# A change to a kernel

A Trainium2 kernel in raw Bass. Each change is traced through the code before it is run; then its result is given, and at the end why.

## The inputs

From the reference program:

~~~python
D_MODEL = 1024
BATCH = 1
SEQ = 512
DEPTH = 2
HEAD_DIM = 64
A_HEADS = 8
A_KV_HEADS = 2
B_HEADS = 8
B_KV_HEADS = 2
IDX_HEADS = 8
IDX_DIM = 64
WINDOW = 128
BLOCK = 128
TOPK_MAX = 256
ROPE_THETA = 10000.0
D_FF = ((-(-8 * D_MODEL // 3)) + 255) // 256 * 256
ALPHA = (2.0 * DEPTH) ** 0.25
BETA = (8.0 * DEPTH) ** -0.25
A_Q = A_HEADS * HEAD_DIM
A_KV = A_KV_HEADS * HEAD_DIM
B_Q = B_HEADS * HEAD_DIM
B_KV = B_KV_HEADS * HEAD_DIM
I_Q = IDX_HEADS * IDX_DIM
I_K = IDX_DIM
I_W = IDX_HEADS
_PIECES = [A_Q, A_KV, A_KV, B_Q, B_KV, B_KV, I_Q, I_K]
SPLITS = [int(v) for v in np.cumsum(_PIECES)]
D_IN = SPLITS[-1] + I_W
kernel_name = "hybrid_swa_sink_dsa_deepnorm_adaln"
_drawn_inputs = setup_inputs
def setup_inputs(seed: int = 0) -> dict:
    key = jax.random.key(seed)
    ks = jax.random.split(key, 20)
    f32 = jnp.float32
    nrm = lambda k, shape, s: jax.random.normal(k, shape, f32) * s
    x = nrm(ks[0], (BATCH, SEQ, D_MODEL), 1.0)
    c = nrm(ks[1], (BATCH, D_MODEL), 1.0)
    offset = jax.random.randint(ks[2], (BATCH, 1), 0, 1024, dtype=jnp.int32)
    positions = offset + jnp.arange(SEQ, dtype=jnp.int32)[None, :]
    w_ada = nrm(ks[3], (DEPTH, D_MODEL, 6 * D_MODEL), 0.5 * D_MODEL ** -0.5)
    b_ada = nrm(ks[4], (DEPTH, 6 * D_MODEL), 0.01)
    col_scale = np.ones((D_IN,), np.float32)
    col_scale[SPLITS[1]:SPLITS[2]] = BETA
    col_scale[SPLITS[4]:SPLITS[5]] = BETA
    w_in = nrm(ks[5], (DEPTH, D_MODEL, D_IN), D_MODEL ** -0.5) * jnp.asarray(col_scale)
    attn_sinks = nrm(ks[6], (DEPTH, A_HEADS), 1.0)
    g_a = 1.0 + nrm(ks[7], (DEPTH, A_Q), 0.02)
    g_b = 1.0 + nrm(ks[8], (DEPTH, B_Q), 0.02)
    w_o = nrm(ks[9], (DEPTH, A_Q + B_Q, D_MODEL), BETA * (A_Q + B_Q) ** -0.5)
    ln1_g = 1.0 + nrm(ks[10], (DEPTH, D_MODEL), 0.02)
    ln1_b = nrm(ks[11], (DEPTH, D_MODEL), 0.02)
    w_gate = nrm(ks[12], (DEPTH, D_MODEL, D_FF), D_MODEL ** -0.5)
    w_up = nrm(ks[13], (DEPTH, D_MODEL, D_FF), D_MODEL ** -0.5)
    w_down = nrm(ks[14], (DEPTH, D_FF, D_MODEL), BETA * D_FF ** -0.5)
    ln2_g = 1.0 + nrm(ks[15], (DEPTH, D_MODEL), 0.02)
    ln2_b = nrm(ks[16], (DEPTH, D_MODEL), 0.02)
    return {"x": x, "c": c, "positions": positions, "w_ada": w_ada, "b_ada": b_ada,
            "w_in": w_in, "attn_sinks": attn_sinks, "g_a": g_a, "g_b": g_b, "w_o": w_o,
            "ln1_g": ln1_g, "ln1_b": ln1_b, "w_gate": w_gate, "w_up": w_up, "w_down": w_down,
            "ln2_g": ln2_g, "ln2_b": ln2_b}
def setup_inputs(seed=0):
    import zlib
    import numpy as np
    out = dict(_drawn_inputs(seed))
    spreads = {}
    factors = {'attn_sinks': 4.013, 'g_a': 6.032, 'g_b': 5.72}
    for name, (base, spread) in spreads.items():
        noise = np.random.default_rng([zlib.crc32(name.encode()), seed]).standard_normal(out[name].shape)
        drawn = base * np.exp(spread * noise) if base else spread * noise
        out[name] = __import__('jax').numpy.asarray(drawn.astype(out[name].dtype))
    for name, factor in factors.items():
        out[name] = (out[name] * factor).astype(out[name].dtype)
    return out
~~~

## The kernel

This version passes the check below. Parts that the changes do not touch are left out, as marked.

~~~python
from contextlib import ExitStack
import numpy as np
import concourse.bass as bass
from concourse import mybir
F32 = mybir.dt.float32
F32R = mybir.dt.float32r
I32 = mybir.dt.int32
ALU = mybir.AluOpType
ACT = mybir.ActivationFunctionType
P = 128
D_MODEL, SEQ, DEPTH = 1024, 512, 2
HD = 64
HEADS = 8
KV_HEADS = 2
PAIRS = HEADS // KV_HEADS
TOPK = min(256, SEQ // 4)
D_FF = ((-(-8 * D_MODEL // 3)) + 255) // 256 * 256
ALPHA = (2.0 * DEPTH) ** 0.25
LN_EPS, RMS_EPS = 1e-5, 1e-6
ROPE_THETA = 10000.0
T = SEQ // P
KD = D_MODEL // P
HALF = D_MODEL // 2
FC = D_FF // P
FG = (12, FC - 12)
PW = 1024
CW = (512, 328, 512, 256, 512)
CK = (2, 2, 2, 4, 2)
CP = tuple(KD // k for k in CK)
C0P = tuple(sum(CP[:c]) for c in range(5))
WO_P = sum(CP)
GU_P = (WO_P + 8, WO_P + 8 + 2 * FG[0] + FG[0])
DN_P = (GU_P[0] + 2 * FG[0], GU_P[1] + 2 * FG[1])
NP = DN_P[1] + FG[1]
RING = 4
assert NP % RING == 0 and NP == 92 and D_MODEL == 1024 and SEQ == 512
PHASES = [(C0P[c], CP[c]) for c in range(5)] + [(WO_P, 4), (WO_P + 4, 4)]
# ... lines 38 to 40 left out
BANKS = {0: 0, 1: 4, 2: 0, 3: 0, WO0: 0, WO1: 4, DN00: 0, DN01: 4, DN10: 4, DN11: 0}
GU_BANK = (4, 0)
UNITS = [("A", t) for t in range(T)] + [("B", 0), ("B", 1), ("B", 3), ("B", 2)]
IDX_TILES = (3, 2, 1)
WO0_ORDER = (0, 3, 1, 2)
SC_AT = (None, 0, 256, 640)
SC_W = 1152
P_RING = 4
QB_BANK = 5
QB_FREE = 40
PT_RING = 4
DVE_HEADS = (3, 7)
LAG_T, LAG_V = 3, 5
LAG_NORM, LAG_ROOT, LAG_SCALE, LAG_Y, LAG_SPLIT = 6, 7, 8, 11, 12
QB_STEPS = tuple(1 + 7 * n // 3 for n in range(T * CP[4]))
ROPE_AT = tuple(QB_STEPS[CP[4] * t + CP[4] - 1] + 2 for t in range(T))
QB_AT = tuple(r + 3 for r in ROPE_AT)
ASIDE_AT = tuple(range(42, 58, 2))
WO_AT = (42, 47, 52, 57)
MASKS_AT = 40
EARLY_ROUNDS = 3
SH1, SC1, GT1, SH2, SC2, GT2 = range(6)
TAKEN = -3.3e38
CUT = -3.1e38
NEG = -1.0e38
def keys_of(unit):
    kind, t = unit
    lo = max(t - 1, 0) * P if kind == "A" else 0
    return lo, (t + 1) * P
def build_trunk(nc, x, c_col, positions, inv_freq, weights, w_ada, b_ada, ln_col, ln_row, sinks, g_col, out):
    with ExitStack() as ctx:
        def sb(name, shape, dt=F32, on=ctx):
            return on.enter_context(nc.sbuf_tensor(name, shape, dt))
        def sem(name):
            return ctx.enter_context(nc.semaphore(name))
        bank = [ctx.enter_context(nc.psum_tensor(f"bank{i}", [P, 512], F32)) for i in range(8)]
# ... lines 77 to 80 left out
        hT_hi = sb("hT_hi", [P, KD, SEQ], F32R)
        hT_lo = sb("hT_lo", [P, KD, SEQ], F32R)
        scratch = sb("scratch", [P, PW])
        ada_w = sb("ada_w", [P, RING, PW])
        ada_acc = sb("ada_acc", [P, 2, PW])
        gt_row = sb("gt_row", [P, D_MODEL])
        g_row = sb("g_row", [P, D_MODEL])
        b_row = sb("b_row", [P, D_MODEL])
        ident = sb("ident", [P, P])
        ones = sb("ones", [P, P])
        band = sb("band", [P, 2 * P])
        cos_t = sb("cos_t", [P, T, HD])
        sin_t = sb("sin_t", [P, T, HD])
        cc = sb("cc", [P, 2, KD])
        modb = sb("modb", [P, 6 * DEPTH, KD])
# ... lines 96 to 103 left out
        rs_out = sb("rs_out", [P, 32])
        minus_half = sb("minus_half", [P, 1])
        mean_sq = sb("mean_sq", [P, 2, 1])
        rowsum = sb("rowsum", [P, 2, HEADS])
        nmax = sb("nmax", [P, 2, HEADS])
        es = sb("es", [P, 2, HEADS])
        recip = sb("recip", [P, 2, HEADS])
        top8 = sb("top8", [P, T, 8])
        with ExitStack() as att:
            pq = sb("pq", [P, 2, T, 512], on=att)
            pk = sb("pk", [P, T, 256], on=att)
            v_b = sb("v_b", [P, T, P + HD], on=att)
            v_a = sb("v_a", [P, T, P + HD], on=att)
            wi = sb("wi", [P, T, HEADS], on=att)
            qT = sb("qT", [P, 2, PAIRS, SEQ], on=att)
            kT = sb("kT", [P, 3, SEQ], on=att)
            scores = sb("scores", [P, SC_W], on=att)
            pT = sb("pT", [P, PT_RING, 512], on=att)
            y = sb("y", [P, 2, 512], on=att)
        rel = pq[:, 0]
        prob = pq[:, 1]
        angles = pq[:, 1, 0:2]
        with ExitStack() as ffn:
            gu_hi = sb("gu_hi", [P, FG[0], SEQ], F32R, on=ffn)
            gu_lo = sb("gu_lo", [P, FG[0], SEQ], F32R, on=ffn)
            silu_g = sb("silu_g", [P, 2, SEQ], on=ffn)
            gu = sb("gu", [P, 2, SEQ], on=ffn)
            ztmp = sb("ztmp", [P, HALF], on=ffn)
        raw_in = [sem(f"raw_in{i}") for i in range(RING)]
        ada_first_in = [sem(f"ada_first_in{i}") for i in range(RING)]
        ada_in = [sem(f"ada_in{i}") for i in range(RING)]
        x_in = [sem(f"x_in{i}") for i in range(T)]
        small_in = sem("small_in")
        row_in = sem("row_in")
        c_in = sem("c_in")
        out_ready = sem("out_ready")
        out_done = sem("out_done")
        consts = sem("consts")
        pool_step = sem("pool_step")
        hi_ready = sem("hi_ready")
        lo_ready = sem("lo_ready")
        piece_used = sem("piece_used")
        tile_done = sem("tile_done")
        x_transposed = sem("x_transposed")
        coef_ready = sem("coef_ready")
        h_scaled_dve = sem("h_scaled_dve")
        h_scaled_act = sem("h_scaled_act")
        h_hi = sem("h_hi")
        h_lo = sem("h_lo")
        proj_evac = sem("proj_evac")
        y_normed = sem("y_normed")
        y_squared = sem("y_squared")
        roped = sem("roped")
        rotated = sem("rotated")
        tables_ready = sem("tables_ready")
        qk_transposed = sem("qk_transposed")
        qk_ready = sem("qk_ready")
        idx_scored = sem("idx_scored")
        relu_done = sem("relu_done")
        idx_acc = sem("idx_acc")
        scored = sem("scored")
        masked = sem("masked")
        probs = sem("probs")
        sink_diff = sem("sink_diff")
        sink_exp = sem("sink_exp")
        p_transposed = sem("p_transposed")
# ... lines 170 to 194 left out
        def converted(l, p):
            return l * NP + p + 1
        def used(l, p):
            return RING + l * NP + p + 1
        def gained(p):
            l, j = p // NP, (p % NP - WO_P) % 4
            return [(slice(kk * 512, (kk + 1) * 512), gcol[:, l, j // 2, (2 * j + kk) % 4:(2 * j + kk) % 4 + 1])
                    for kk in range(2)]
        def slot(l, p):
            return (l * NP + p) % RING
        def place(q, t):
            return WO0_ORDER.index(t) if q == WO0 else t
        def wait_phase(eng, l, q, t):
            if place(q, t) < T - 1:
                eng.wait_ge(tile_done, l * 33 + 3 * q + place(q, t) + 1)
            else:
                eng.wait_ge(piece_used, used(l, PHASES[q][0] + PHASES[q][1] - 1))
        def dve_chunks(stage, t):
            return 0 if stage > 0 and t < 2 else 4
        def scaled_dve(stage, t):
            return t + 1 if stage == 0 else T + 2 * (stage - 1) + max(t - 1, 0)
        def at_tile(stage, t):
            return T * stage + t + 1
        def at_chunk(l, c, t):
            return 20 * l + 4 * c + t + 1
        def at_head(l, u, h):
            return 64 * l + 8 * u + h + 1
        def at_unit(l, u):
            return 8 * l + u + 1
        def at_z(l, q, t):
            return 24 * l + 4 * (q - WO0) + t + 1
        def rs_index(l, r):
            return 16 * l + r
        def qk_bank(c, t):
            return 2 if c == 4 else 4 + t
        def gu_before(l, g):
            return l * FC + g * FG[0]
        def s_bank(n):
            return bank[3 + n % 2] if n < QB_FREE else bank[(QB_BANK, 3, 4)[(n - QB_FREE) % 3]]
        def on_dve(u, h):
            return u >= 4 and h in DVE_HEADS
        dve_heads = 4 * len(DVE_HEADS)
        def wait_pT(eng, l, u, h):
            flat = [(a, b) for a in range(8) for b in range(HEADS) if (a, b) <= (u, h)]
            n_dve = sum(on_dve(a, b) for a, b in flat)
            if on_dve(u, h):
                eng.wait_ge(pT_dve, l * dve_heads + n_dve)
            else:
                eng.wait_ge(pT_act, l * (64 - dve_heads) + len(flat) - n_dve)
        def back(u, h, n):
            i = 8 * u + h - n
            return None if i < 0 else (i // 8, i % 8)
        def rope_views(c, t):
            heads = (8, 4, 8, 2, 8)[c]
            v = pk[:, t, 0:heads * HD] if c in (1, 3) else pq[:, (c // 2) % 2, t, :]
            return heads, [a.rearrange("p (h d) -> p h d", h=heads)
                           for a in (v, scratch[:, 0:heads * HD], scratch[:, 512:512 + heads * HD])]
        def rotate(engine, c, t):
            heads, (v, a, b) = rope_views(c, t)
            n = HD // 2
            def over_heads(table, d0, d1):
                return table[:, t, d0:d1].unsqueeze(1).to_broadcast([P, heads, d1 - d0])
            engine.tensor_tensor(b[:, :, 0:n], v[:, :, n:HD], over_heads(sin_t, 0, n), ALU.mult)
            engine.tensor_tensor(b[:, :, n:HD], v[:, :, 0:n], over_heads(sin_t, n, HD), ALU.mult)
            return engine.tensor_tensor(a, v, over_heads(cos_t, 0, HD), ALU.mult)
        def rotate_sum(engine, c, t):
            _, (v, a, b) = rope_views(c, t)
            return engine.tensor_tensor(v, a, b, ALU.add)
# ... lines 263 to 284 left out
        def _(pool):
            fetched = [2 * KD]
            def ada_fetch(upto):
                while fetched[0] < upto:
                    n = fetched[0]
                    if n >= RING:
                        pool.wait_ge(ada_used, n - RING + 1)
                    pool.dma_start(ada_w[:, n % RING, :], w_ada[n // KD, n % KD]).then_inc(ada_in[n % RING], 16)
                    fetched[0] += 1
            def rsqrt(l, r):
                n = rs_index(l, r)
                pool.wait_ge(rs_asked, n + 1)
                nc.gpsimd.tensor_tensor(rs_out[:, n:n + 1], rs_in[:, n:n + 1], minus_half[:], ALU.pow)\
                    .then_inc(rs_done, 1)
            def rope(l, c, t):
                pool.wait_ge(proj_evac, at_chunk(l, c, t))
                if at_chunk(l, c, t) > 1:
                    pool.wait_ge(roped, at_chunk(l, c, t) - 1)
                rotate(nc.gpsimd, c, t).then_inc(rotated, 1)
                pool.wait_ge(rotated, 2 * T * l + T * (c // 4) + t + 1)
                rotate_sum(nc.gpsimd, c, t).then_inc(roped, 1)
            def ln_rows(stage):
                if stage > 1:
                    pool.wait_ge(affine_done, at_tile(stage - 2, T - 1))
                pool.dma_start(g_row[:], ln_row[stage - 1, 0:1, :].to_broadcast([P, D_MODEL])).then_inc(row_in, 16)
                pool.dma_start(b_row[:], ln_row[stage - 1, 1:2, :].to_broadcast([P, D_MODEL])).then_inc(row_in, 16)
            nc.gpsimd.memset(minus_half[:], -0.5).then_inc(pool_step, 1)
            nc.gpsimd.memset(ident[:], 0.0).then_inc(pool_step, 1)
            nc.gpsimd.memset(band[:], 0.0).then_inc(pool_step, 1)
            nc.gpsimd.memset(ones[:], 1.0).then_inc(consts, 1)
            pool.wait_ge(pool_step, 3)
            nc.gpsimd.affine_select(out=ident[:], in_=ident[:], compare_op=ALU.not_equal, fill=1.0, base=0,
                                    pattern=[[-1, P]], channel_multiplier=1).then_inc(consts, 1)
            nc.gpsimd.affine_select(out=band[:, 0:P], in_=band[:, 0:P], compare_op=ALU.is_ge, fill=NEG, base=-1,
                                    pattern=[[1, P]], channel_multiplier=-1).then_inc(consts, 1)
            nc.gpsimd.affine_select(out=band[:, P:2 * P], in_=band[:, P:2 * P], compare_op=ALU.is_ge, fill=NEG,
                                    base=0, pattern=[[-1, P]], channel_multiplier=1).then_inc(consts, 1)
            for l in range(DEPTH):
                if l == 0:
                    ada_fetch(2 * KD + 4 + RING)
                    pool.wait_ge(tables_ready, 1)
                for t in range(T):
                    rope(l, 0, t)
                    if l == 0:
                        ada_fetch(3 * KD + t + 1)
                if l == 0:
                    ada_fetch(4 * KD + RING)
                for i in range(64 + LAG_ROOT):
                    if i in ASIDE_AT and l == 0:
                        ada_fetch(4 * KD + RING + ASIDE_AT.index(i) + 1)
                    if i in ROPE_AT:
                        rope(l, 4, ROPE_AT.index(i))
                    if (i - LAG_ROOT) % 8 == 7 and i > LAG_ROOT:
                        rsqrt(l, (i - LAG_ROOT) // 8)
                ln_rows(2 * l + 1)
                for t in range(T):
                    rsqrt(l, 8 + t)
                if l == 0:
                    base = 5 * KD + RING
                    with pool.Fori(0, FG[0] // 2) as i:
                        for j in range(KD):
                            pool.wait_ge(ada_used, i * KD + (base + j - RING + 1))
                            pool.dma_start(ada_w[:, j % RING, :], w_ada[i + (base + j) // KD, (base + j) % KD])\
                                .then_inc(ada_in[j % RING], 16)
                    fetched[0] = base + KD * FG[0] // 2
# ... lines 350 to 354 left out
        def _(pe):
            nc.tensor.sem_inc(piece_used, RING)
            def wait_piece(l, p):
                pe.wait_ge(hi_ready, converted(l, p))
                pe.wait_ge(lo_ready, converted(l, p))
            def split_product(dst, a_hi, a_lo, b_hi, b_lo, first, last):
                pe.matmul(dst, a_hi, b_hi, start=first, stop=False)
                pe.matmul(dst, a_hi, b_lo, start=False, stop=False)
                return pe.matmul(dst, a_lo, b_hi, start=False, stop=last)
            def transpose_x(stage, t, b0):
                if stage == 0:
# ... lines 366 to 376 left out
            def reduce_mod(g, b):
                if g == 0:
                    pe.wait_ge(consts, 4)
                pe.wait_ge(ada_used, (g + 1) * KD)
                for k in range(KD):
                    m = pe.matmul(bank[b][:, k:k + 1], ada_acc[:, g % 2, k * P:(k + 1) * P], ones[:, 0:1],
                                  start=True, stop=True)
                m.then_inc(mod_reduced, 1)
            def spread_gate(l, which, b):
                pe.wait_ge(gt_diag, 2 * l + which + 1)
                for half in range(2):
                    m = pe.matmul(bank[b + half][:], ones[:], scratch[:, half * 512:(half + 1) * 512],
                                  start=True, stop=True)
                m.then_inc(gt_spread, 1)
# ... lines 391 to 451 left out
            def project(l, c, j0, j1):
                def wait_tile(t):
                    if c == 1:
                        pe.wait_ge(h_scaled_dve, scaled_dve(2 * l, T - 1))
                        pe.wait_ge(h_scaled_act, at_tile(2 * l, T - 1))
                    else:
                        pe.wait_ge(proj_evac, at_chunk(l, (None, None, 0, 2, 3)[c], t))
                accumulate(l, c, j0, j1, hT_hi, hT_lo, CK[c], CW[c], wait_tile)
            def wait_bank2(l, before):
                kind, n = before
                if kind == "y":
                    pe.wait_ge(yT_hi, at_unit(l, n))
                    pe.wait_ge(yT_lo, at_unit(l, n))
                elif kind == "qb":
                    pe.wait_ge(qk_ready, at_chunk(l, 4, n))
                else:
                    pe.wait_ge(proj_evac, at_chunk(l, 3, T - 1))
            def transpose_qk(l, c, t, before=None):
                pe.wait_ge(roped, at_chunk(l, c, t))
                if c == 0:
                    pe.wait_ge(proj_evac, at_chunk(l, 1, t))
                elif c == 2:
                    pe.wait_ge(relu_done, 24 * (l + 1))
                elif c < 4:
                    pe.wait_ge(qk_ready, at_chunk(l, c - 1, t))
                else:
                    wait_bank2(l, before)
                for j in range((4, 2, 4, 1, 4)[c]):
                    src = pk[:, t, j * P:(j + 1) * P] if c in (1, 3) else pq[:, (c // 2) % 2, t, j * P:(j + 1) * P]
                    m = pe.transpose(bank[qk_bank(c, t)][:, j * P:(j + 1) * P], src, ident[:])
                m.then_inc(qk_transposed, 1)
            def index_scores(l):
                for i, t in enumerate(IDX_TILES):
                    for h in range(HEADS):
                        n = 24 * l + 8 * i + h
                        if i == 0 and h < 4:
                            pe.wait_ge(qk_ready, at_chunk(l, 1, T - 1))
                        else:
                            pe.wait_ge(relu_done, n - 3)
                        g = 64 * (h % 2)
                        pe.matmul(bank[4 + h % 4][:, 0:(t + 1) * P], qT[g:g + HD, 0, h // 2, t * P:(t + 1) * P],
                                  kT[g:g + HD, 0, 0:(t + 1) * P], start=True, stop=True).then_inc(idx_scored, 1)
            def head_scores(l, u, h):
                kind, t = UNITS[u]
                lo, hi = keys_of(UNITS[u])
                n = 8 * u + h
                if n < 2:
                    pe.wait_ge(qk_ready, at_chunk(l, 3, T - 1))
                    pe.wait_ge(proj_evac, at_chunk(l, 3, T - 1))
                else:
                    pe.wait_ge(masked, at_head(l, u, h) - (2 if n < QB_FREE else 3))
                if n == QB_FREE:
                    pe.wait_ge(proj_evac, at_chunk(l, 4, T - 1))
                if kind == "B" and h == 0:
                    pe.wait_ge(qk_ready, at_chunk(l, 4, t))
                g = 64 * (h % 2)
                q, k = (1, 2) if kind == "A" else (0, 1)
                pe.matmul(s_bank(n)[:, 0:hi - lo], qT[g:g + HD, q, h // 2, t * P:(t + 1) * P],
                          kT[g:g + HD, k, lo:hi], start=True, stop=True).then_inc(scored, 1)
            def transpose_p(l, u, h):
                lo, hi = keys_of(UNITS[u])
                pe.wait_ge(probs, at_head(l, u, h))
                if l == 0 and (u, h) < (0, 2):
                    pe.wait_ge(mod_taken, 4)
                if before := back(u, h, 2):
                    wait_pT(pe, l, *before)
                n = 8 * u + h
                for b in range((hi - lo) // P):
                    m = pe.transpose(bank[6 + h % 2][:, b * P:(b + 1) * P],
                                     prob[:, n % P_RING, b * P:(b + 1) * P], ident[:])
                m.then_inc(p_transposed, 1)
            def head_values(l, u, h):
                kind, t = UNITS[u]
                lo, hi = keys_of(UNITS[u])
                wait_pT(pe, l, u, h)
                if h == 0:
                    if u >= 2:
                        pe.wait_ge(y_ready, at_unit(l, u - 2))
                    else:
                        pe.wait_ge(proj_evac, at_chunk(l, 3, T - 1))
                v = v_a if kind == "A" else v_b
                g = 64 * (h % 2)
                nb = (hi - lo) // P
                w = P if h < HEADS - 1 else HD
                for b in range(nb):
                    m = pe.matmul(bank[u % 2][:, h * HD:h * HD + w], pT[:, h % PT_RING, b * P:(b + 1) * P],
                                  v[:, lo // P + b, g:g + w], start=b == 0, stop=b == nb - 1)
                m.then_inc(av_done, 1)
            def transpose_y(l, u, before):
                pe.wait_ge(y_ready, at_unit(l, u))
                wait_bank2(l, before)
                for j in range(4):
                    m = pe.transpose(bank[2][:, j * P:(j + 1) * P], y[:, u % 2, j * P:(j + 1) * P], ident[:])
                m.then_inc(y_transposed, 1)
            def project_qb(l, t, j):
# ... lines 547 to 549 left out
                if j == 0 and t > 0:
                    pe.wait_ge(proj_evac, at_chunk(l, 4, t - 1))
                rows = slice(t * P, (t + 1) * P)
                s = slot(l, p)
# ... lines 554 to 583 left out
            def attention(l):
                in_bank2 = ("chunk", 3)
                for i in range(64 + LAG_Y):
                    if i < 64:
                        head_scores(l, i // 8, i % 8)
                    if 0 <= i - LAG_T < 64:
                        transpose_p(l, (i - LAG_T) // 8, (i - LAG_T) % 8)
                    if i in QB_STEPS:
                        project_qb(l, QB_STEPS.index(i) // CP[4], QB_STEPS.index(i) % CP[4])
                    if 0 <= i - LAG_V < 64:
                        head_values(l, (i - LAG_V) // 8, (i - LAG_V) % 8)
                    if i - 64 - LAG_V in (0, 1):
                        out_first(l, WO0_ORDER[i - 64 - LAG_V])
                    if i in QB_AT:
                        transpose_qk(l, 4, QB_AT.index(i), in_bank2)
                        in_bank2 = ("qb", QB_AT.index(i))
                    if (i - LAG_Y) % 8 == 7 and i > LAG_Y:
                        transpose_y(l, (i - LAG_Y) // 8, in_bank2)
                        in_bank2 = ("y", (i - LAG_Y) // 8)
            def gate_up(l, g):
                s0 = slot(l, GU_P[g])
                b0 = GU_BANK[g]
                def wait_turn(j, i):
                    pe.wait_ge(hi_ready, i * 4 + converted(l, GU_P[g] + j))
                    pe.wait_ge(lo_ready, i * 4 + converted(l, GU_P[g] + j))
                    pe.wait_ge(gate_read if j % 2 == 0 else gu_ready, i * 2 + (gu_before(l, g) + j // 2 + 1))
                def product(j, cols):
                    s = (s0 + j) % RING
                    for k in range(KD):
                        w = slice(k * P, (k + 1) * P)
                        m = split_product(bank[b0 + j][:, cols], w_hi[:, s, w], w_lo[:, s, w],
                                          hT_hi[:, k, cols], hT_lo[:, k, cols], k == 0, k == KD - 1)
                    return m
                def reduce_ada(i):
                    pe.wait_ge(ada_used, i * KD + 6 * KD)
                    for k in range(KD):
                        m = pe.matmul(bank[0][:, k:k + 1], ada_acc[:, 1, k * P:(k + 1) * P], ones[:, 0:1],
                                      start=True, stop=True)
                    m.then_inc(mod_reduced, 1)
# ... lines 623 to 638 left out
                with pe.Fori(1 - g, FG[g] // 2) as i:
                    for j in range(4):
                        wait_turn(j, i)
                        product(j, slice(0, SEQ)).then_inc(piece_used, 1)
                    if (l, g) == (0, 0):
                        reduce_ada(i)
# ... lines 645 to 680 left out
            for l in range(DEPTH):
# ... lines 682 to 695 left out
                if l == 0:
                    pe.wait_ge(qk_ready, at_chunk(l, 3, T - 1))
                    reduce_mod(2, 6)
                    reduce_mod(3, 7)
                attention(l)
                def wait_wo1(t):
                    if t == 0:
                        pe.wait_ge(gt_taken, 2 * l + 1)
                        pe.wait_ge(mod_taken, 4)
                        pe.wait_ge(masked, at_head(l, 7, 7))
                        wait_pT(pe, l, 7, 6)
                        wait_pT(pe, l, 7, 7)
                    if l == 0 and t == 3:
                        pe.wait_ge(mod_taken, 5)
# ... lines 710 to 730 left out
        def _(act):
# ... lines 732 to 745 left out
            def build_h(stage, t, b0, upto):
# ... lines 747 to 765 left out
                nc.scalar.activation(hT_hi[:, :, t * P:(t + 1) * P],
                                     scratch[:].rearrange("p (k s) -> p k s", k=KD), ACT.Copy).then_inc(h_hi, 1)
            def evacuate(l, c, t):
                wait_phase(act, l, c, t)
                src = bank[QB_BANK if c == 4 else BANKS[c] + t]
                if c in (0, 2, 4):
                    if c == 4:
                        act.wait_ge(idx_acc, 24 * (l + 1))
                    elif l > 0 and c == 0:
                        act.wait_ge(qk_transposed, at_chunk(l - 1, 4, t))
                    elif l > 0:
                        act.wait_ge(p_transposed, 64 * l)
                    nc.scalar.activation(pq[:, (c // 2) % 2, t, :], src[:], ACT.Copy).then_inc(proj_evac, 1)
                elif c == 1:
                    if l > 0:
                        act.wait_ge(qk_transposed, at_chunk(l - 1, 3, t))
                    for d in range(2):
                        nc.scalar.activation(pk[:, t, d * HD:(d + 1) * HD], src[:, 0:HD], ACT.Copy)
                    nc.scalar.activation(pk[:, t, P:2 * P], src[:, HD:HD + P], ACT.Copy)
                    nc.scalar.activation(v_b[:, t, 0:P], src[:, HD + P:HD + 2 * P], ACT.Copy)
                    nc.scalar.activation(v_b[:, t, P:P + HD], src[:, HD + P:2 * HD + P], ACT.Copy)
                    nc.scalar.activation(wi[:, t, :], src[:, HD + 2 * P:HD + 2 * P + HEADS], ACT.Copy,
                                         scale=HEADS ** -0.5 * HD ** -0.5).then_inc(proj_evac, 1)
                else:
                    act.wait_ge(qk_transposed, at_chunk(l, 1, t))
                    nc.scalar.activation(pk[:, t, 0:P], src[:, 0:P], ACT.Copy)
                    nc.scalar.activation(v_a[:, t, 0:P], src[:, P:2 * P], ACT.Copy)
                    nc.scalar.activation(v_a[:, t, P:P + HD], src[:, P:P + HD], ACT.Copy).then_inc(proj_evac, 1)
            def copy_qk(l, c, t):
                act.wait_ge(qk_transposed, at_chunk(l, c, t))
                if c == 4 and t == 0:
                    act.wait_ge(idx_scored, 24 * (l + 1))
                n = (4, 2, 4, 1, 4)[c]
                cols = slice(t * P, (t + 1) * P)
                if c in (1, 3):
                    dst = kT[:, 0:2, cols] if c == 1 else kT[:, 2:3, cols]
                else:
                    dst = qT[:, (c // 2) % 2, :, cols]
                nc.scalar.activation(dst, bank[qk_bank(c, t)][:, 0:n * P].rearrange("p (j s) -> p j s", j=n), ACT.Copy)\
                    .then_inc(qk_ready, 1)
            def relu(l, i, h):
                n = 24 * l + 8 * i + h
                act.wait_ge(idx_scored, n + 1)
                if 8 * i + h >= P_RING:
                    act.wait_ge(idx_acc, n - P_RING + 1)
                else:
                    act.wait_ge(qk_transposed, at_chunk(l, 0, T - 1))
                w = (IDX_TILES[i] + 1) * P
                nc.scalar.activation(rel[:, (8 * i + h) % P_RING, 0:w], bank[4 + h % 4][:, 0:w], ACT.Relu)\
                    .then_inc(relu_done, 1)
            def exponential(l, u, h):
                lo, hi = keys_of(UNITS[u])
                n = 8 * u + h
                act.wait_ge(masked, at_head(l, u, h))
                p = prob[:, n % P_RING, 0:hi - lo]
                nc.scalar.activation(p, p, ACT.Exp, scale=-1.0, bias=nmax[:, u % 2, h:h + 1],
                                     accum_out=rowsum[:, u % 2, h:h + 1]).then_inc(probs, 1)
            def copy_p(l, u, h):
                lo, hi = keys_of(UNITS[u])
                act.wait_ge(p_transposed, at_head(l, u, h))
                if before := back(u, h, PT_RING):
                    act.wait_ge(av_done, at_head(l, *before))
                nc.scalar.activation(pT[:, h % PT_RING, 0:hi - lo], bank[6 + h % 2][:, 0:hi - lo], ACT.Copy)\
                    .then_inc(pT_act, 1)
            def sink_weight(l, u):
                act.wait_ge(sink_diff, 4 * l + u + 1)
                nc.scalar.activation(es[:, u % 2, :], es[:, u % 2, :], ACT.Exp).then_inc(sink_exp, 1)
            def square_y(l, u):
                act.wait_ge(y_normed, at_unit(l, u))
                nc.scalar.activation(bank[u % 2][:], y[:, u % 2, :], ACT.Square, scale=512 ** -0.5,
                                     accum_out=mean_sq[:, u % 2, :]).then_inc(y_squared, 1)
            def scale_y(l, u):
                n = rs_index(l, u)
                act.wait_ge(rs_done, n + 1)
                act.wait_ge(y_squared, at_unit(l, u))
                nc.scalar.activation(y[:, u % 2, :], y[:, u % 2, :], ACT.Copy, scale=rs_out[:, n:n + 1])\
                    .then_inc(y_ready, 1)
            def split_y(l, u):
                kind, t = UNITS[u]
                act.wait_ge(y_transposed, at_unit(l, u))
                k0 = 0 if kind == "A" else 4
                nc.scalar.activation(hT_hi[:, k0:k0 + 4, t * P:(t + 1) * P],
                                     bank[2][:].rearrange("p (k s) -> p k s", k=4), ACT.Copy).then_inc(yT_hi, 1)
            def attention(l):
                for i in range(64 + LAG_SPLIT):
                    if i < 64:
                        exponential(l, i // 8, i % 8)
                        u, h = i // 8, i % 8
                        if h == 7 and UNITS[u][0] == "A":
                            sink_weight(l, u)
                    if 0 <= i - LAG_T < 64:
                        u, h = (i - LAG_T) // 8, (i - LAG_T) % 8
                        if not on_dve(u, h):
                            copy_p(l, u, h)
                    if i - 1 in QB_STEPS[CP[4] - 1::CP[4]]:
                        evacuate(l, 4, QB_STEPS.index(i - 1) // CP[4])
                    for lag, part in ((LAG_NORM, square_y), (LAG_SCALE, scale_y), (LAG_SPLIT, split_y)):
                        if (i - lag) % 8 == 7 and i > lag:
                            part(l, (i - lag) // 8)
                    if i in QB_AT:
                        copy_qk(l, 4, QB_AT.index(i))
                    if i in WO_AT:
                        convert(l, WO_P + WO_AT.index(i) + 1)
            def feed(l, g):
                p0 = GU_P[g]
                f0 = gu_before(l, g)
                s0 = slot(l, p0)
                with act.Fori(0, FG[g] // 2) as i:
                    for f in range(2):
# ... lines 875 to 877 left out
                        for j in (2 * f + 4, 2 * f + 5):
                            s = (s0 + j) % RING
                            act.wait_ge(raw_in[s], i * 16 + 16 * ((l * NP + p0 + j) // RING + 1))
                            act.wait_ge(piece_used, i * 4 + (l * NP + p0 + j + 1))
                            nc.scalar.activation(w_hi[:, s, :], w_raw[:, s, :], ACT.Copy).then_inc(hi_ready, 1)
                        act.wait_ge(gu_ready, i * 2 + (f0 + f + 1 + 2))
                        nc.scalar.activation(gu_hi[:, bass.ds(i * 2 + f, 1), :], gu[:, f:f + 1, :], ACT.Copy)\
                            .then_inc(gu_hi_ready, 1)
                conv[0] += 4 * (FG[g] // 2)
            act.dma_start(cc[:, 0, :], c_col).then_inc(c_in, 16)
            act.wait_ge(c_in, 16)
            nc.scalar.activation(cc[:, 1, :], cc[:, 0, :], ACT.Silu).then_inc(rope_table, 1)
            for dst, src in ((modb[:], b_ada), (lnc[:], ln_col), (gcol[:], g_col)):
                act.dma_start(dst, src).then_inc(small_in, 16)
            act.dma_start(nsink[:], sinks.to_broadcast([P, DEPTH, HEADS])).then_inc(small_in, 16)
            act.dma_start(angles[:, 0, 0:32], inv_freq.to_broadcast([P, 32])).then_inc(small_in, 16)
# ... lines 894 to 943 left out
        def _(dve):
# ... lines 945 to 947 left out
            def step(ins):
                steps[0] += 1
                ins.then_inc(dve_step, 1)
                dve.wait_ge(dve_step, steps[0])
# ... lines 952 to 966 left out
            def ada_group(g, k0=0, k1=KD):
                for k in range(k0, k1):
                    n = g * KD + k
                    if k > 0:
                        dve.wait_ge(ada_used, n)
                    ada_piece(n, k, g)
# ... lines 973 to 986 left out
            def take_mod(g, b):
                dve.wait_ge(mod_reduced, g + 1)
                nc.vector.tensor_tensor(mod[:, g, :], bank[b][:, 0:KD], modb[:, g, :], ALU.add)\
                    .then_inc(mod_taken, 1)
                dve.wait_ge(mod_taken, g + 1)
            def h_coefficients(stage):
                l, second = stage // 2, stage % 2
                sh, sc = mod[:, 6 * l + 3 * second, :], mod[:, 6 * l + 3 * second + 1, :]
                nc.vector.scalar_tensor_tensor(out=hcoef[:, stage, 0, :], in0=sc, scalar=1.0,
                                               in1=lnc[:, stage, 0, :], op0=ALU.add, op1=ALU.mult)
                step(nc.vector.scalar_tensor_tensor(out=hcoef[:, stage, 1, :], in0=sc, scalar=1.0,
                                                    in1=lnc[:, stage, 1, :], op0=ALU.add, op1=ALU.mult))
                nc.vector.tensor_tensor(hcoef[:, stage, 1, :], hcoef[:, stage, 1, :], sh, ALU.add)\
                    .then_inc(coef_ready, 1)
                dve.wait_ge(coef_ready, stage + 1)
            def gate_diagonal(l, which):
                g = 6 * l + (GT1, GT2)[which]
                if which == 0:
                    dve.wait_ge(roped, at_chunk(l, 4, T - 1))
                else:
                    dve.wait_ge(h_lo, at_tile(2 * l + 1, T - 1))
                step(nc.vector.tensor_scalar(mod[:, g, :], mod[:, g, :], 1.0, None, ALU.add))
                nc.vector.tensor_tensor(scratch[:].rearrange("p (k s) -> p k s", k=KD),
                                        ident[:].unsqueeze(1).to_broadcast([P, KD, P]),
                                        mod[:, g, :].unsqueeze(2).to_broadcast([P, KD, P]), ALU.mult)\
                    .then_inc(gt_diag, 1)
            def take_gate(l, which, b):
                dve.wait_ge(gt_spread, 2 * l + which + 1)
                for half in range(2):
                    m = nc.vector.tensor_copy(gt_row[:, half * 512:(half + 1) * 512], bank[b + half][:])
                m.then_inc(gt_taken, 1)
                dve.wait_ge(gt_taken, 2 * l + which + 1)
            def scale_h(stage, t, b0):
                dve.wait_ge(x_transposed, at_tile(stage, t))
                if stage > 0 or t > 0:
                    dve.wait_ge(h_hi, at_tile(stage, t) - 1)
                    dve.wait_ge(h_lo, at_tile(stage, t) - 1)
                for k in range(dve_chunks(stage, t)):
                    m = nc.vector.tensor_scalar(scratch[:, k * P:(k + 1) * P],
                                                bank[b0 + 2 * (t % 2)][:, k * P:(k + 1) * P],
                                                hcoef[:, stage, 0, k:k + 1], hcoef[:, stage, 1, k:k + 1],
                                                ALU.mult, ALU.add)
                m.then_inc(h_scaled_dve, 1)
            def split_h(stage, t):
                dve.wait_ge(h_hi, at_tile(stage, t))
                cols = slice(t * P, (t + 1) * P)
                nc.vector.tensor_tensor(hT_lo[:, :, cols], scratch[:].rearrange("p (k s) -> p k s", k=KD),
                                        hT_hi[:, :, cols].bitcast(F32), ALU.subtract).then_inc(h_lo, 1)
            def rope(l, c, t):
                dve.wait_ge(proj_evac, at_chunk(l, c, t))
                if at_chunk(l, c, t) > 1:
                    dve.wait_ge(roped, at_chunk(l, c, t) - 1)
                step(rotate(nc.vector, c, t))
                rotate_sum(nc.vector, c, t).then_inc(roped, 1)
            def add_index_head(l, i, h):
                t = IDX_TILES[i]
# ... lines 1043 to 1071 left out
            def top_masks():
                dve.wait_ge(dve_step, steps[0])
                step(nc.vector.tensor_scalar(scores[:], scores[:], CUT, NEG, ALU.is_gt, ALU.mult))
            def mask_scores(l, u, h):
                kind, t = UNITS[u]
                lo, hi = keys_of(UNITS[u])
                n = 8 * u + h
                dve.wait_ge(scored, at_head(l, u, h))
                if n >= P_RING:
                    dve.wait_ge(p_transposed, at_head(l, u, h) - P_RING)
                else:
                    dve.wait_ge(qk_transposed, at_chunk(l, 2, T - 1))
                if h == 0 and u >= 2:
                    dve.wait_ge(probs, at_head(l, u - 2, 7))
# ... lines 1086 to 1091 left out
                nc.vector.tensor_tensor_reduce(out=prob[:, n % P_RING, 0:hi - lo], in0=s_bank(n)[:, 0:hi - lo],
                                               in1=mask, scale=-(HD ** -0.5), scalar=start, op0=ALU.add,
                                               op1=ALU.min, accum_out=nmax[:, u % 2, h:h + 1]).then_inc(masked, 1)
            def copy_p(l, u, h):
                lo, hi = keys_of(UNITS[u])
                dve.wait_ge(p_transposed, at_head(l, u, h))
                if before := back(u, h, PT_RING):
                    dve.wait_ge(av_done, at_head(l, *before))
                nc.vector.tensor_copy(pT[:, h % PT_RING, 0:hi - lo], bank[6 + h % 2][:, 0:hi - lo]).then_inc(pT_dve, 1)
            def sink_difference(l, u):
                dve.wait_ge(masked, at_head(l, u, 7))
                nc.vector.tensor_tensor(es[:, u % 2, :], nmax[:, u % 2, :], nsink[:, l, :], ALU.subtract)\
                    .then_inc(sink_diff, 1)
# ... lines 1105 to 1121 left out
            def ask_root(l, u):
                n = rs_index(l, u)
                dve.wait_ge(y_squared, at_unit(l, u))
                nc.vector.tensor_scalar(rs_in[:, n:n + 1], mean_sq[:, u % 2, :], RMS_EPS, None, ALU.add)\
                    .then_inc(rs_asked, 1)
            def split_y(l, u):
                kind, t = UNITS[u]
                k0 = 0 if kind == "A" else 4
                dve.wait_ge(yT_hi, at_unit(l, u))
                cols = slice(t * P, (t + 1) * P)
                nc.vector.tensor_tensor(hT_lo[:, k0:k0 + 4, cols], bank[2][:].rearrange("p (k s) -> p k s", k=4),
                                        hT_hi[:, k0:k0 + 4, cols].bitcast(F32), ALU.subtract).then_inc(yT_lo, 1)
# ... lines 1134 to 1146 left out
            def moments(l, second, t):
                r = rs_index(l, 8 + 4 * second + t)
                dve.wait_ge(dve_step, steps[0])
                step(nc.vector.bn_aggr(mean_var[:, t, :], stats[:, t, :, :]))
                nc.vector.tensor_scalar(rs_in[:, r:r + 1], mean_var[:, t, 1:2], LN_EPS, None, ALU.add)\
                    .then_inc(rs_asked, 1)
            def normalise(l, second, t):
                r = rs_index(l, 8 + 4 * second + t)
                dve.wait_ge(rs_done, r + 1)
                nc.vector.tensor_scalar(xs[:, t, :], xs[:, t, :], mean_var[:, t, 0:1], rs_out[:, r:r + 1],
                                        ALU.subtract, ALU.mult).then_inc(xhat_ready, 1)
# ... lines 1158 to 1176 left out
                def convert_next(n):
                    convert(pieces[0], pieces[1] + n)
# ... lines 1179 to 1194 left out
            def affine(stage, t):
                dve.wait_ge(row_in, 32 * stage)
                dve.wait_ge(x_transposed, at_tile(stage, t))
                step(nc.vector.tensor_tensor(xs[:, t, :], xs[:, t, :], g_row[:], ALU.mult))
                nc.vector.tensor_tensor(xs[:, t, :], xs[:, t, :], b_row[:], ALU.add).then_inc(affine_done, 1)
                dve.wait_ge(affine_done, at_tile(stage - 1, t))
# ... lines 1201 to 1231 left out
            def rope_signs():
                dve.wait_ge(rope_table, 2)
                s = angles[:, 1, 0:128].rearrange("p (t d) -> p t d", t=T)
                c = angles[:, 1, 128:256].rearrange("p (t d) -> p t d", t=T)
                nc.vector.tensor_scalar(sin_t[:, :, 0:32], s, -1.0, None, ALU.mult)
                nc.vector.tensor_copy(sin_t[:, :, 32:64], s)
                nc.vector.tensor_copy(cos_t[:, :, 0:32], c)
                nc.vector.tensor_copy(cos_t[:, :, 32:64], c).then_inc(tables_ready, 1)
                dve.wait_ge(tables_ready, 1)
            def attention(l):
                done = EARLY_ROUNDS
                for i in range(64 + LAG_SPLIT):
                    if i < 64:
                        u, h = i // 8, i % 8
                        mask_scores(l, u, h)
                        if h == 7 and UNITS[u][0] == "A":
                            sink_difference(l, u)
                    if i < MASKS_AT:
                        upto = EARLY_ROUNDS + (TOPK // 8 - EARLY_ROUNDS) * (i + 1) // MASKS_AT
                        top_rounds(done, upto)
                        done = upto
                        if i == MASKS_AT - 1:
                            top_masks()
                    if 0 <= i - LAG_T < 64:
                        u, h = (i - LAG_T) // 8, (i - LAG_T) % 8
                        if on_dve(u, h):
                            copy_p(l, u, h)
                    for lag, part in ((LAG_NORM, norm_y), (LAG_ROOT, ask_root), (LAG_SPLIT, split_y)):
                        if (i - lag) % 8 == 7 and i > lag:
                            part(l, (i - lag) // 8)
                    if i in WO_AT:
                        convert(l, WO_P + WO_AT.index(i) + 1)
                    if i in ASIDE_AT:
                        k = ASIDE_AT.index(i)
                        if l == 0:
                            ada_group(4, k, k + 1)
                        elif k % 2 == 0:
                            affine(2 * l, k // 2)
# ... lines 1270 to 1274 left out
                def low_half(i, j):
                    s = (s0 + j) % RING
                    dve.wait_ge(hi_ready, i * 4 + converted(l, p0 + j))
                    nc.vector.tensor_tensor(w_lo[:, s, :], w_raw[:, s, :], w_hi[:, s, :].bitcast(F32),
                                            ALU.subtract).then_inc(lo_ready, 1)
# ... lines 1280 to 1431 left out
    for half in range(2):
        cols = slice(half * HALF, (half + 1) * HALF)
# ... lines 1434 to 1447 left out
def paired(a, axis):
    axis = axis % a.ndim
    n = a.shape[axis] // HEADS
    s = a.shape
    b = a.reshape(s[:axis] + (KV_HEADS, PAIRS, n) + s[axis + 1:])
    return np.swapaxes(b, axis, axis + 1).reshape(s)
def kernel(x, c, positions, w_ada, b_ada, w_in, attn_sinks, g_a, g_b, w_o,
# ... lines 1455 to 1457 left out
    def columns(a):
        a = np.asarray(a)
        return np.ascontiguousarray(np.moveaxis(a.reshape(a.shape[:-1] + (-1, P)), -1, 0))
# ... lines 1461 to 1463 left out
    one, zero = np.ones((D_MODEL,), np.float32), np.zeros((D_MODEL,), np.float32)
    rows = np.stack([np.stack([g, b]) for l in range(DEPTH)
                     for g, b in ((ln1_g[l], ln1_b[l]), (ln2_g[l], ln2_b[l]))])
    before = np.concatenate([np.stack([one, zero])[None], rows[:-1]])
# ... lines 1468 to 1482 left out
    for name, a in arrays.items():
        a = np.ascontiguousarray(a)
        ins[f"in_{name}"] = a
        aps[name] = nc.dram_tensor(f"in_{name}", a.shape, mybir.dt.from_np(a.dtype), kind="ExternalInput").ap()
    out = nc.dram_tensor("trunk_out", (T, P, D_MODEL), F32, kind="ExternalOutput").ap()
# ... lines 1488 to 1491 left out
~~~

## The check

Each version is built for the chip and then run in the instruction-level simulator with its race detector on. The run must end, and the outputs must be finite and agree with the reference within bounds. A version can fail by a data race, a semaphore race, a deadlock, NaN or inf, wrong values, a read of memory that it has not written, or a refusal by the build. The simulator fills memory that was never written with NaN and refuses most reads of bytes that still belong to an earlier tile.

## Change 1, to the kernel above

~~~diff
--- before.py
+++ after.py
@@ -116,12 +116,13 @@
             v_a = sb("v_a", [P, T, P + HD], on=att)
             wi = sb("wi", [P, T, HEADS], on=att)
             qT = sb("qT", [P, 2, PAIRS, SEQ], on=att)
-            kT = sb("kT", [P, 3, SEQ], on=att)
+            kiT = sb("kiT", [P, SEQ], on=att)
+            kT = sb("kT", [P, 2, KV_HEADS, SEQ], on=att)
             scores = sb("scores", [P, SC_W], on=att)
             pT = sb("pT", [P, PT_RING, 512], on=att)
-            y = sb("y", [P, 2, 512], on=att)
         rel = pq[:, 0]
         prob = pq[:, 1]
+        y = gt_row[:].rearrange("p (b n) -> p b n", b=2)
         angles = pq[:, 1, 0:2]
         with ExitStack() as ffn:
             gu_hi = sb("gu_hi", [P, FG[0], SEQ], F32R, on=ffn)
@@ -151,6 +152,7 @@
         h_hi = sem("h_hi")
         h_lo = sem("h_lo")
         proj_evac = sem("proj_evac")
+        keys_zeroed = sem("keys_zeroed")
         y_normed = sem("y_normed")
         y_squared = sem("y_squared")
         roped = sem("roped")
@@ -327,6 +329,11 @@
                     rope(l, 0, t)
                     if l == 0:
                         ada_fetch(3 * KD + t + 1)
+                pool.wait_ge(roped, at_chunk(l, 0, T - 1))
+                for g in range(KV_HEADS):
+                    other = slice((1 - g) * HD, (2 - g) * HD)
+                    nc.gpsimd.memset(kT[other, :, g, :], 0.0).then_inc(keys_zeroed, 1)
+                    pool.wait_ge(keys_zeroed, 2 * l + g + 1)
                 if l == 0:
                     ada_fetch(4 * KD + RING)
                 for i in range(64 + LAG_ROOT):
@@ -490,7 +497,7 @@
                             pe.wait_ge(relu_done, n - 3)
                         g = 64 * (h % 2)
                         pe.matmul(bank[4 + h % 4][:, 0:(t + 1) * P], qT[g:g + HD, 0, h // 2, t * P:(t + 1) * P],
-                                  kT[g:g + HD, 0, 0:(t + 1) * P], start=True, stop=True).then_inc(idx_scored, 1)
+                                  kiT[g:g + HD, 0:(t + 1) * P], start=True, stop=True).then_inc(idx_scored, 1)
             def head_scores(l, u, h):
                 kind, t = UNITS[u]
                 lo, hi = keys_of(UNITS[u])
@@ -504,10 +511,11 @@
                     pe.wait_ge(proj_evac, at_chunk(l, 4, T - 1))
                 if kind == "B" and h == 0:
                     pe.wait_ge(qk_ready, at_chunk(l, 4, t))
-                g = 64 * (h % 2)
-                q, k = (1, 2) if kind == "A" else (0, 1)
-                pe.matmul(s_bank(n)[:, 0:hi - lo], qT[g:g + HD, q, h // 2, t * P:(t + 1) * P],
-                          kT[g:g + HD, k, lo:hi], start=True, stop=True).then_inc(scored, 1)
+                if n == 0:
+                    pe.wait_ge(keys_zeroed, 2 * (l + 1))
+                a = int(kind == "A")
+                pe.matmul(s_bank(n)[:, 0:hi - lo], qT[:, a, h // 2, t * P:(t + 1) * P],
+                          kT[:, a, h % 2, lo:hi], start=True, stop=True).then_inc(scored, 1)
             def transpose_p(l, u, h):
                 lo, hi = keys_of(UNITS[u])
                 pe.wait_ge(probs, at_head(l, u, h))
@@ -798,9 +806,15 @@
                 n = (4, 2, 4, 1, 4)[c]
                 cols = slice(t * P, (t + 1) * P)
                 if c in (1, 3):
-                    dst = kT[:, 0:2, cols] if c == 1 else kT[:, 2:3, cols]
-                else:
-                    dst = qT[:, (c // 2) % 2, :, cols]
+                    src = bank[qk_bank(c, t)]
+                    if c == 1:
+                        nc.scalar.activation(kiT[:, cols], src[:, 0:P], ACT.Copy)
+                    for g in range(KV_HEADS):
+                        half = slice(g * HD, (g + 1) * HD)
+                        m = nc.scalar.activation(kT[half, c // 2, g, cols], src[half, (n - 1) * P:n * P], ACT.Copy)
+                    m.then_inc(qk_ready, 1)
+                    return
+                dst = qT[:, (c // 2) % 2, :, cols]
                 nc.scalar.activation(dst, bank[qk_bank(c, t)][:, 0:n * P].rearrange("p (j s) -> p j s", j=n), ACT.Copy)\
                     .then_inc(qk_ready, 1)
             def relu(l, i, h):
@@ -848,15 +862,15 @@
                                      bank[2][:].rearrange("p (k s) -> p k s", k=4), ACT.Copy).then_inc(yT_hi, 1)
             def attention(l):
                 for i in range(64 + LAG_SPLIT):
+                    if 0 <= i - LAG_T < 64:
+                        u, h = (i - LAG_T) // 8, (i - LAG_T) % 8
+                        if not on_dve(u, h):
+                            copy_p(l, u, h)
                     if i < 64:
                         exponential(l, i // 8, i % 8)
                         u, h = i // 8, i % 8
                         if h == 7 and UNITS[u][0] == "A":
                             sink_weight(l, u)
-                    if 0 <= i - LAG_T < 64:
-                        u, h = (i - LAG_T) // 8, (i - LAG_T) % 8
-                        if not on_dve(u, h):
-                            copy_p(l, u, h)
                     if i - 1 in QB_STEPS[CP[4] - 1::CP[4]]:
                         evacuate(l, 4, QB_STEPS.index(i - 1) // CP[4])
                     for lag, part in ((LAG_NORM, square_y), (LAG_SCALE, scale_y), (LAG_SPLIT, split_y)):
~~~

### Trace

1. The hunks in order.
   - Allocation: `kT` [P,3,512] is replaced by `kiT` [P,512] and `kT` [P,2,2,512]. `y` becomes a view of `gt_row`.
   - A new semaphore `keys_zeroed`.
   - Pool: two memsets of `kT` per layer, after the four `rope(l, 0, t)`.
   - PE `index_scores`: reads `kiT`.
   - PE `head_scores`: one wait at n == 0, contraction over 128 partitions, indices `a` and `h % 2`.
   - ACT `copy_qk`: c = 1 and c = 3 copy by partition halves.
   - ACT `attention`: `copy_p` of head i-3 now precedes `exponential` of head i.

2. Space. Old `kT` is 6 KiB per partition and `y` 4 KiB. New `kiT` is 2 KiB, `kT` 8 KiB and `y` 0. The `att` total is unchanged, so nothing grows.

3. Do the shifted offsets create a new overlap with the `ffn` buffers? Up to `qT`, `att` holds 16+4+3+3+0.125+16 = 42.125 KiB. The key buffers now end at 52.125, `scores` at 56.625 and `pT` at 64.625. `ffn` puts `gu_lo` at 24-48, `silu_g` at 48-52, `gu` at 52-56 and `ztmp` at 56-58. So `kT` now meets `silu_g` and a little of `gu`, while `scores` meets `gu` and `ztmp`. The last PE reads of `kT` in a layer precede `scored`, `masked` and the whole output phase, so ffn writes come later. `scores` is read as a mask by DVE, before its attention loop ends. In the other direction, layer 1 writes these bytes only after its first projections, which follow layer 0's down phase. `pT` met `ztmp` before too. No live pair is found.

4. Zeroing. For g = 0, `other` is partitions 64..127 of `kT[:, :, 0, :]`; for g = 1 it is 0..63 of `kT[:, :, 1, :]`. Both are SBUF fp32 memsets, legal on GpSimd. Does the layer 1 memset meet layer 0's readers? Pool first passes `pool.wait_ge(roped, at_chunk(l, 0, T - 1))`, for layer 1 the value 20+3+1 = 24. That rope waited `proj_evac` 24, and `evacuate` waited `piece_used` of the phase, which PE raises after all its down-phase matmuls. DVE's and ACT's FFN work precedes the h split that feeds this projection. Closed. For layer 0 the wait is for 4, reached by Pool's own increments; DVE's rope of chunk 1 waits for 4 before raising 5.

5. `keys_zeroed` counts 1, 2 in layer 0 and 3, 4 in layer 1. Pool waits after each memset, at `2 * l + g + 1`: 1, 2, 3, 4. PE waits `2 * (l + 1)`: 2, then 4. There is one incrementer and every increment is followed by a wait, so no ambiguous count. The memsets depend on nothing from PE attention, so no cycle. Layer 1 zeroes again, needed because the FFN overwrote those bytes.

6. `copy_qk`. For c = 1, n = 2: columns 0:128 hold the index key, twice over since `pk[:, t, d * HD:...]` is written for d = 0 and 1, and go to `kiT`. Columns 128:256 hold the B keys. `src[half, (n - 1) * P:n * P]` picks 128:256, to `kT[half, 0, g]`. For c = 3, n = 1: columns 0:128 go to `kT[half, 1, g]`. Halves start at partition 0 or 64 on both sides. Written: (0..63, g=0) and (64..127, g=1); zeroed: (64..127, g=0) and (0..63, g=1). Together they cover every byte and never overlap, so ACT and Pool may run in either order. The increment is on the last ACT instruction; the Trainium skill calls ScalarE's queue strict FIFO with updates firing on completion, and `evacuate` has the same multi-write form. The early `return` skips only the q path.

7. `head_scores`. Old A used q 1, k 2; new `a` = 1 reads `qT[:, 1]` and `kT[:, 1]`, filled by c = 2 and c = 3. Old B used q 0, k 1; new `a` = 0 reads c = 4's queries and c = 1's B keys. Head 0 uses group 0: partitions 0..63 give its dot product, the others give head 1's query times 0. Head 7 uses group 1 and pair 3, the live half being 64..127. Could NaN times zero arise? `qT` is copied over all 128 partitions with finite values for every tile before use (`qk_ready` of c = 3 last tile at n < 2, c = 4 tile t for B). The zeroes are waited for at n == 0 and PE issues in order. Shapes: K = 128, M = 128, N up to 512, one bank. Closed.

8. `index_scores` reads `kiT[g:g + HD, ...]` beside `qT[g:g + HD, ...]`, the same start partition on both, and both halves of `kiT` hold the same key. The wait is `qk_ready` of (1, T-1), covering the `kiT` write that precedes that increment on ACT.

9. `y` in `gt_row`: size 1024 = 2 x 512, and `y[:, u % 2, :]` is still a valid index. Does `take_gate(l, 0)` overwrite a live `y`? It waits `gt_spread`, which needs `gate_diagonal`, which waits `roped` of (4, T-1); that comes from Pool at i = 38, so timing alone does not protect `y`. DVE program order can. The printed DVE `attention` body holds neither call; lines 1270 to 1274 sit between it and `low_half`, and their count fits the header of a feed function, though they are unseen. If `take_gate` follows the loop, DVE has passed `split_y` of unit 7 at i = 75. That waited `yT_hi`, which waited `y_transposed` of unit 7, the last reader of `y`; the ACT reads in `square_y` and `scale_y` precede `y_ready`. Closed under that placement.

10. The other direction: layer 1's `norm_y` writes over layer 0's second gate. The gate is consumed by the residual work (body left out), evidently DVE work, completed before the last of layer 1's h is built. `affine`, the deferred work inside attention, reads `g_row` and `b_row`, not `gt_row`. Closed as far as the lines show.

11. ACT reorder. At i = 3, `copy_p(0)` waits `p_transposed` 1. PE step 3 issues `head_scores(3)`, needing `masked` 2, then `transpose_p(0)`, needing `probs` 1 from ACT step 0. No use of exp(3), so no cycle. Middle, i = 40: `copy_p(37)` needs PE step 40; `head_scores(40)` needs `masked` of head 37 and `proj_evac` of (4, 3), which ACT raised at i = 37. B's first head of tile 3 at i = 48 needs `qk_ready`, raised by ACT at i = 41. The `av_done` wait for head i-7 is met at PE step i-2. DVE's mask(i) needs transposition of head i-4, from PE step i-1. Last, i = 66: `copy_p(63)` with no exponential beside it.

12. Did the old order protect anything? `copy_p` carries its own waits for bank 6 + h % 2 and for the `pT` slot. In layer 1 the first four heads have no `av_done` wait, but `p_transposed` follows `probs`, which follows `masked` on DVE, after all `ztmp` use. `rowsum` reuse is ordered by `masked`: `norm_y(u-2)` runs at step 8u-3, before mask(8u). Closed.

13. Weighing: no fault is found. The riskiest access is `y` living in `gt_row`; `dve.wait_ge(yT_hi, at_unit(l, u))` in the last `split_y` closes it if `take_gate` follows the loop. Next are the zeroed halves, closed by `pe.wait_ge(keys_zeroed, 2 * (l + 1))`. The forecast is a pass, with residual doubt from the unseen gate placement.

Verdict before the run: it passes the check (chance of passing: 85 in 100).

### Result

The version passed the check.

## Why change 1 passed

A near version failed with a data race:

~~~text
RaceCondition: Serialization hazard (Pool instruction with Q7 core 4 writing SBUF partitions 64-79 then Pool instruction with Q7 core 0 writing SBUF partitions 64-79): the earlier instruction is Pool instruction #39 and engine Pool is only synchronized with Pool instructions through #38 when the current instruction issues; two Q7 cores both reading, or both writing, the same 16 SBUF partitions at the same time can corrupt data and hang the Pool engine (seen on trn2 hardware). Make the Pool engine wait for the earlier instruction's completion before it issues the current one.
Earlier instruction:
[cut]
~~~

From that version to this one:

~~~diff
--- before.py
+++ after.py
@@ -330,8 +330,9 @@
                     if l == 0:
                         ada_fetch(3 * KD + t + 1)
+                pool.wait_ge(roped, at_chunk(l, 0, T - 1))
                 for g in range(KV_HEADS):
                     other = slice((1 - g) * HD, (2 - g) * HD)
-                    m = nc.gpsimd.memset(kT[other, :, g, :], 0.0)
-                    m.then_inc(keys_zeroed, 1)
+                    nc.gpsimd.memset(kT[other, :, g, :], 0.0).then_inc(keys_zeroed, 1)
+                    pool.wait_ge(keys_zeroed, 2 * l + g + 1)
                 if l == 0:
                     ada_fetch(4 * KD + RING)
~~~

Most exposed are the two added Pool memsets. The memset for `g` = 0 starts at partition 64, so Q7 core 0 writes 64-79. By the start-0 map, core 4 writes 64-79 in a full-height `rotate_sum`. The near version's message names exactly this: core 4 on 64-79, then core 0 on 64-79, "synchronized with Pool instructions through #38" while the earlier is #39.

The pair is likely the last `rotate_sum` of `rope(0, 0, 3)` and the first memset, since `pool.wait_ge(rotated, ...)` stands just before that sum. The line that orders them is the added `pool.wait_ge(roped, at_chunk(l, 0, T - 1))`, value 4 in layer 0 and 24 in layer 1.

The added `pool.wait_ge(keys_zeroed, 2 * l + g + 1)` also has Pool itself wait for the memsets before the full-height `rope(l, 4, 0)`. The near version had no such Pool wait, but no separate run shows that it was needed. The two memsets cover disjoint partitions.

The rule comes from the message; the Trainium skill's GPSIMD page adds that consecutive Pool instructions are no barrier between cores. The zeroes reach PE through `pe.wait_ge(keys_zeroed, 2 * (l + 1))`. The pass settles nothing about the chip.

The trace in hindsight. The forecast was right, but the trace never raised the risk that the near version failed on. Step 4 used the `roped` wait only for layer 0's readers and for its own count, and step 5 treated the `keys_zeroed` waits as count hygiene; neither mapped Q7 cores to partitions.

Step 11 is false in "Last, i = 66: `copy_p(63)`": head 63 is u = 7, h = 7, so `on_dve` holds and DVE copies it; ACT's last copy is head 62 at i = 65. Step 3's "`kT` now meets `silu_g` and a little of `gu`" lists the new overlaps. The new `kT` spans 44.125-52.125 KiB, so it also meets `gu_lo` up to 48, as the old `kT` at 42.125-48.125 already did.

Steps 9 and 10 rested on left-out lines for gate placement and residual use; the run reported no fault there.

To carry over. When Pool instructions with different start partitions are added beside full-height ones, map each operand's Q7 cores from its own start partition, and check for a Pool wait on the earlier instruction's completion wherever different cores touch the same 16 partitions.
